# Deferred third-branch product on the vector engine, earlier filler matmuls in the first group, and a two-step signal for the final spread

A Trainium2 kernel in raw Bass, reviewed for correctness before it was run.

## The reference

~~~python
import math
import jax, jax.numpy as jnp
from jax import lax
import numpy as np
D_MODEL = 1024
BATCH = 1
SEQ = 512
DEPTH = 2
ROPE_THETA = 10000.0
NORM_EPS = 1e-6
BRANCH_W = D_MODEL // 2
N_BRANCH = 3
GLA_HEADS = 4
GLA_DV = BRANCH_W // GLA_HEADS
GLA_DK = GLA_DV // 2
GLA_RANK = 16
GLA_TAU = 16.0
GLA_CHUNK = 64
GLA_QK_W = GLA_HEADS * GLA_DK
DIFF_HEADS = 4
DIFF_D = BRANCH_W // (2 * DIFF_HEADS)
DIFF_QK_W = DIFF_HEADS * 2 * DIFF_D
DIFF_QBLOCK = 128
DIL_HEADS = 8
DIL_HD = BRANCH_W // DIL_HEADS
DIL_W = DIL_HEADS * DIL_HD
DIL_PATTERNS = ((128, 1), (512, 4), (2048, 16))
DIL_QBLOCK = 64
IN_SPLITS = (
    GLA_QK_W, GLA_QK_W, BRANCH_W, BRANCH_W, GLA_RANK, GLA_RANK,
    DIFF_QK_W, DIFF_QK_W, BRANCH_W, BRANCH_W,
    DIL_W, DIL_W, BRANCH_W, BRANCH_W,
    N_BRANCH * D_MODEL,
)
IN_COLS = sum(IN_SPLITS)
kernel_name = "hybrid_gla_diff_dilated_encoder"
def rms_norm(x, g):
    xf = x.astype(jnp.float32)
    y = xf * lax.rsqrt(jnp.mean(xf * xf, axis=-1, keepdims=True) + NORM_EPS)
    return (y * g.astype(jnp.float32)).astype(x.dtype)
def rope_tables(seq, dim):
    inv = 1.0 / (ROPE_THETA ** (jnp.arange(0, dim, 2, dtype=jnp.float32) / dim))
    ang = jnp.arange(seq, dtype=jnp.float32)[:, None] * inv[None, :]
    return jnp.cos(ang), jnp.sin(ang)
def apply_rope(x, cos, sin):
    x1, x2 = jnp.split(x.astype(jnp.float32), 2, axis=-1)
    return jnp.concatenate([x1 * cos - x2 * sin, x2 * cos + x1 * sin], axis=-1).astype(x.dtype)
def split_points():
    pts, acc = [], 0
    for s in IN_SPLITS[:-1]:
        acc += s
        pts.append(acc)
    return pts
def gla_one_direction(q, k, v, log_a):
    B, H, S, DK = q.shape
    DV = v.shape[-1]
    C = GLA_CHUNK
    N = S // C
    q = q.reshape(B, H, N, C, DK)
    k = k.reshape(B, H, N, C, DK)
    v = v.reshape(B, H, N, C, DV)
    b = jnp.cumsum(log_a.reshape(B, H, N, C, DK), axis=3)
    b_last = b[:, :, :, -1:, :]
    q_hat = q * jnp.exp(b)
    k_hat = k * jnp.exp(-b)
    tri = jnp.tril(jnp.ones((C, C), dtype=bool))
    att = jnp.where(tri, jnp.einsum('bhncd,bhnjd->bhncj', q_hat, k_hat), 0.0)
    o_intra = jnp.einsum('bhncj,bhnje->bhnce', att, v)
    k_end = k * jnp.exp(b_last - b)
    upd = jnp.einsum('bhncd,bhnce->nbhde', k_end, v)
    decay = jnp.moveaxis(jnp.exp(b_last[:, :, :, 0, :]), 2, 0)[..., None]
    def step(state, inp):
        d, u = inp
        return d * state + u, state
    _, s_in = lax.scan(step, jnp.zeros((B, H, DK, DV), q.dtype), (decay, upd))
    o_inter = jnp.einsum('bhncd,nbhde->bhnce', q_hat, s_in)
    return (o_intra + o_inter).reshape(B, H, S, DV)
def diff_attention(q, k, v, lam):
    B, H, _, S, d = q.shape
    nb = S // DIFF_QBLOCK
    qb = jnp.moveaxis(q.reshape(B, H, 2, nb, DIFF_QBLOCK, d), 3, 0)
    scale = d ** -0.5
    def block(qblk):
        s = jnp.einsum('bhtqd,bhtkd->bhtqk', qblk, k, preferred_element_type=jnp.float32) * scale
        p = jax.nn.softmax(s, axis=-1)
        w = p[:, :, 0] - lam * p[:, :, 1]
        return jnp.einsum('bhqk,bhke->bhqe', w.astype(v.dtype), v)
    o = lax.map(block, qb)
    return jnp.moveaxis(o, 0, 2).reshape(B, H, S, 2 * d)
def dilated_window_attention(q, k, v, dilation, half):
    B, H, S, hd = q.shape
    Sr = S // dilation
    bq = math.gcd(DIL_QBLOCK, Sr)
    nb = Sr // bq
    L = bq + 2 * half
    def to_classes(t):
        return t.reshape(B, H, Sr, dilation, hd).transpose(0, 1, 3, 2, 4)
    qc, kc, vc = to_classes(q), to_classes(k), to_classes(v)
    pad = ((0, 0), (0, 0), (0, 0), (half, half), (0, 0))
    kp = jnp.pad(kc, pad)
    vp = jnp.pad(vc, pad)
    idx = (jnp.arange(nb) * bq)[:, None] + jnp.arange(L)[None, :]
    kb = kp[:, :, :, idx, :]
    vb = vp[:, :, :, idx, :]
    qb = qc.reshape(B, H, dilation, nb, bq, hd)
    s = jnp.einsum('bhrnqd,bhrnld->bhrnql', qb, kb, preferred_element_type=jnp.float32) * (hd ** -0.5)
    rel = jnp.arange(L)[None, :] - half - jnp.arange(bq)[:, None]
    src = idx[:, None, :] - half
    valid = (jnp.abs(rel) <= half)[None] & (src >= 0) & (src < Sr)
    s = jnp.where(valid, s, -1e30)
    lse = jax.nn.logsumexp(s, axis=-1)
    p = jnp.exp(s - lse[..., None])
    o = jnp.einsum('bhrnql,bhrnld->bhrnqd', p.astype(v.dtype), vb)
    o = o.reshape(B, H, dilation, Sr, hd).transpose(0, 1, 3, 2, 4).reshape(B, H, S, hd)
    lse = lse.reshape(B, H, dilation, Sr).transpose(0, 1, 3, 2).reshape(B, H, S)
    return o, lse
def hybrid_layer(x, layer, cos_b, sin_b, cos_c, sin_c, norm_g, w_in, gla_gate_up, gla_gate_b,
                 gla_norm_g, diff_lambda, diff_norm_g, w_branch, w_out):
    B, S, _ = x.shape
    f32 = jnp.float32
    h = rms_norm(x, norm_g)
    proj = jnp.einsum('bsd,dc->bsc', h, w_in)
    (a_q, a_k, a_v, a_g, a_lf, a_lb,
     b_q, b_k, b_v, b_g,
     c_q, c_k, c_v, c_g, merge) = jnp.split(proj, split_points(), axis=-1)
    def heads(t, n):
        return t.reshape(B, S, n, -1).transpose(0, 2, 1, 3)
    qa = heads(a_q, GLA_HEADS).astype(f32) * (GLA_DK ** -0.5)
    ka = heads(a_k, GLA_HEADS).astype(f32)
    va = heads(a_v, GLA_HEADS).astype(f32)
    la_f = heads(jax.nn.log_sigmoid((a_lf @ gla_gate_up[0] + gla_gate_b[0]).astype(f32)) / GLA_TAU, GLA_HEADS)
    la_b = heads(jax.nn.log_sigmoid((a_lb @ gla_gate_up[1] + gla_gate_b[1]).astype(f32)) / GLA_TAU, GLA_HEADS)
    flip = lambda t: jnp.flip(t, axis=2)
    o_a = gla_one_direction(qa, ka, va, la_f) + flip(gla_one_direction(flip(qa), flip(ka), flip(va), flip(la_b)))
    o_a = rms_norm(o_a.transpose(0, 2, 1, 3), gla_norm_g).reshape(B, S, BRANCH_W).astype(x.dtype)
    y_a = o_a * jax.nn.silu(a_g)
    qb = apply_rope(b_q.reshape(B, S, DIFF_HEADS, 2, DIFF_D).transpose(0, 2, 3, 1, 4), cos_b, sin_b)
    kb = apply_rope(b_k.reshape(B, S, DIFF_HEADS, 2, DIFF_D).transpose(0, 2, 3, 1, 4), cos_b, sin_b)
    vb = heads(b_v, DIFF_HEADS)
    lam_init = 0.8 - 0.6 * math.exp(-0.3 * layer)
    dl = diff_lambda.astype(f32)
    lam = jnp.exp(jnp.sum(dl[0] * dl[1])) - jnp.exp(jnp.sum(dl[2] * dl[3])) + lam_init
    o_b = diff_attention(qb, kb, vb, lam)
    o_b = rms_norm(o_b.transpose(0, 2, 1, 3), diff_norm_g) * (1.0 - lam_init)
    y_b = o_b.reshape(B, S, BRANCH_W).astype(x.dtype) * jax.nn.silu(b_g)
    qc = apply_rope(heads(c_q, DIL_HEADS), cos_c, sin_c)
    kc = apply_rope(heads(c_k, DIL_HEADS), cos_c, sin_c)
    vc = heads(c_v, DIL_HEADS)
    outs, lses = [], []
    for window, dil in DIL_PATTERNS:
        o_g, lse_g = dilated_window_attention(qc, kc, vc, dil, window // (2 * dil))
        outs.append(o_g)
        lses.append(lse_g)
    wts = jax.nn.softmax(jnp.stack(lses, axis=0), axis=0)
    o_c = jnp.einsum('gbhs,gbhsd->bhsd', wts, jnp.stack(outs, axis=0).astype(f32))
    y_c = o_c.transpose(0, 2, 1, 3).reshape(B, S, BRANCH_W).astype(x.dtype) * jax.nn.silu(c_g)
    y = jnp.stack([y_a, y_b, y_c], axis=2)
    z = jnp.einsum('bsgw,gwd->bsgd', y, w_branch)
    gates = jax.nn.sigmoid(merge.reshape(B, S, N_BRANCH, D_MODEL))
    mixed = jnp.sum(gates * z, axis=2)
    return x + jnp.einsum('bsd,de->bse', mixed, w_out)
def setup_inputs(seed: int = 0) -> dict:
    key = jax.random.key(seed)
    ks = jax.random.split(key, 12)
    nrm = jax.random.normal
    return {
        "x": nrm(ks[0], (BATCH, SEQ, D_MODEL), jnp.float32),
        "norm_g": 1.0 + 0.02 * nrm(ks[1], (DEPTH, D_MODEL), jnp.float32),
        "w_in": nrm(ks[2], (DEPTH, D_MODEL, IN_COLS), jnp.float32) * D_MODEL ** -0.5,
        "gla_gate_up": nrm(ks[3], (DEPTH, 2, GLA_RANK, GLA_QK_W), jnp.float32) * GLA_RANK ** -0.5,
        "gla_gate_b": 0.02 * nrm(ks[4], (DEPTH, 2, GLA_QK_W), jnp.float32),
        "gla_norm_g": 1.0 + 0.02 * nrm(ks[5], (DEPTH, GLA_DV), jnp.float32),
        "diff_lambda": 0.1 * nrm(ks[6], (DEPTH, 4, DIFF_D), jnp.float32),
        "diff_norm_g": 1.0 + 0.02 * nrm(ks[7], (DEPTH, 2 * DIFF_D), jnp.float32),
        "w_branch": nrm(ks[8], (DEPTH, N_BRANCH, BRANCH_W, D_MODEL), jnp.float32) * BRANCH_W ** -0.5,
        "w_out": nrm(ks[9], (DEPTH, D_MODEL, D_MODEL), jnp.float32) * D_MODEL ** -0.5,
        "final_norm_g": 1.0 + 0.02 * nrm(ks[10], (D_MODEL,), jnp.float32),
    }
def reference(x, norm_g, w_in, gla_gate_up, gla_gate_b, gla_norm_g, diff_lambda, diff_norm_g,
              w_branch, w_out, final_norm_g):
    S = x.shape[1]
    cos_b, sin_b = rope_tables(S, DIFF_D)
    cos_c, sin_c = rope_tables(S, DIL_HD)
    for layer in range(DEPTH):
        x = hybrid_layer(x, layer, cos_b, sin_b, cos_c, sin_c, norm_g[layer], w_in[layer],
                         gla_gate_up[layer], gla_gate_b[layer], gla_norm_g[layer],
                         diff_lambda[layer], diff_norm_g[layer], w_branch[layer], w_out[layer])
    return rms_norm(x, final_norm_g)
_drawn_inputs = setup_inputs
def setup_inputs(seed=0):
    import zlib
    import numpy as np
    out = dict(_drawn_inputs(seed))
    spreads = {}
    factors = {'gla_gate_b': 8.0, 'gla_norm_g': 6.054, 'diff_norm_g': 8.0, 'final_norm_g': 2.918}
    for name, (base, spread) in spreads.items():
        noise = np.random.default_rng([zlib.crc32(name.encode()), seed]).standard_normal(out[name].shape)
        drawn = base * np.exp(spread * noise) if base else spread * noise
        out[name] = __import__('jax').numpy.asarray(drawn.astype(out[name].dtype))
    for name, factor in factors.items():
        out[name] = (out[name] * factor).astype(out[name].dtype)
    return out
~~~

## The kernel before

This version passed the check below.

Parts that the change does not touch are left out, as marked.

~~~python
import math
from contextlib import ExitStack
import numpy as np
import concourse.bass as bass
from concourse import mybir
F32 = mybir.dt.float32
F32R = mybir.dt.float32r
U32 = mybir.dt.uint32
ACT = mybir.ActivationFunctionType
ALU = mybir.AluOpType
AX_X = mybir.AxisListType.X
P = 128
DEPTH, S, D = 2, 512, 1024
KT = D // P
QB = S // P
NG = 4
DK, DV = 64, 128
RANK = 16
CH = 64
NC = S // CH
HD = 64
THETA, EPS = 10000.0, 1e-6
PATTERNS = ((128, 1), (512, 4), (2048, 16))
TAU = 16.0
TILES = ["v0", "v1", "v2", "v3", "a", "bq", "bk", "cq", "ck", "ag", "bg", "cg", "m0", "m1", "m2", "m3", "m4", "m5"]
NT = len(TILES)
T = {name: n for n, name in enumerate(TILES)}
UNIT_TILES = TILES[4:]
GU = 3 + len(UNIT_TILES)
ROWS_LAYER = 1 + NG * GU + 12 + 8
BRANCH_ROW, OUT_ROW = 1 + NG * GU, 1 + NG * GU + 12
RAW = 3
LOADS_FIRST = [len([n for n in range(4) if (n + 1) % RAW == s]) for s in range(RAW)]
LOADS_GROUP = [len(range(s, GU, RAW)) for s in range(RAW)]
LOADS_LAYER = [LOADS_FIRST[s] + NG * LOADS_GROUP[s] + len([c for c in range(3, 20) if (c + 2) % RAW == s]) for s in range(RAW)]
assert sum(LOADS_LAYER) == ROWS_LAYER
SLOT = [1, 2, 0, 3, 0, 1, 2, 3, 0, 1, 2, 3, 0, 1, 2, 0, 3]
VALUES = ["bv", "cv", "av"]
assert len(SLOT) == GU and (GU - 3) % RAW == 2
SPLIT = 4
OUT_SLOT = [3, 1, 2, 0]
BRANCH_SLOTS = 3
LAYER_TILES = 1 + NG * NT + 24 + 8
BRANCH_TILE, OUT_TILE = 1 + NG * NT, 1 + NG * NT + 24
FILLERS = ["cg", "m0", "m1", "m2", "m3", "m4", "m5"]
BY_DVE = ["ag", "bg", "cg"]
BY_ACT = [n for n in TILES if n not in BY_DVE]
C_GA, C_GD, C_LI, C_DL, NPAR = 0, 1, 2, 4, 260
# ... lines 49 to 87 left out
def build(nc, x_d, w_d, par_d, up_d, gain_d, cos_d, sin_d, lmask_d, cmask_d, gmask_d, ident_d, out_d, gate_d, xkeep_d):
    with ExitStack() as ctx:
        def sb(name, shape, dt=F32):
            return ctx.enter_context(nc.sbuf_tensor(name, shape, dt))
        def bank(name):
            return ctx.enter_context(nc.psum_tensor(name, [P, S], F32))
        def sig(name, per, credit=0):
            return Signal(ctx.enter_context(nc.semaphore(name)), per, credit)
# ... lines 96 to 111 left out
        with nc.sbuf_tensor("group", [P, 3 * NG, S], F32) as group:
            pass
        yl = sb("yl", [P, 3 * NG, S], F32R)
        v = group[:, 0:3, :].rearrange("p a s -> p (a s)").rearrange("p (b c) -> p b c", b=QB)
        sg = group[:, 3:6, :]
        cum = group[:, 6, :]
        rest = group[:, 7, :]
# ... lines 119 to 152 left out
        turn = [bank("turn0"), bank("turn1")]
        obank, mbank = bank("obank"), bank("mbank")
        zbanks = score + turn + [obank, mbank]
        s_x = [sig(f"s_x{n}", 16) for n in range(4)]
        s_const = sig("s_const", 16 * 6)
# ... lines 158 to 172 left out
        turn_done = sig("turn_done", 12)
        out_done = sig("out_done", 5)
        act_free = sig("act_free", len(BY_ACT) * NG, 2)
        xsq_done = sig("xsq_done", KT)
# ... lines 177 to 207 left out
        t_ready = sig("t_ready", KT)
        hl_ready = sig("hl_ready", KT)
        cum_ready = sig("cum_ready", 1)
        a_read = sig("a_read", 1)
        b_rotated = sig("b_rotated", 1)
        b_parts = sig("b_parts", 1)
        att_ready = sig("att_ready", 1)
        state_ready = sig("state_ready", 1)
        max_ready = sig("max_ready", 16)
        w_ready = sig("w_ready", 12)
        y_read = sig("y_read", 3, 1)
        sq_low_done = sig("sq_low_done", 2)
        s_mean = sig("s_mean", 0)
        dve_grp = sig("dve_grp", 35)
        ab_normed = sig("ab_normed", 1)
        yl_ready = sig("yl_ready", 3 * NG)
        z_read = sig("z_read", 24, 6)
        mixed = sig("mixed", 8, 2)
        dve_mix = sig("dve_mix", 24)
        x_ready = sig("x_ready", 8, 8)
        out_ready = sig("out_ready", 5)
        std_done = sig("std_done", 1)
        inv_done = sig("inv_done", 1)
        spread = sig("spread", 1)
        split_done = sig("split_done", ROWS_LAYER, RAW)
        yh_ab = sig("yh_ab", 2 * NG)
        c_rotated = sig("c_rotated", 1)
        c_parts = sig("c_parts", 1)
        pool_grp = sig("pool_grp", 3)
        out_pool = sig("out_pool", 3)
        pool_high = sig("pool_high", ROWS_LAYER)
        swapped = sig("swapped", 2 * 64)
        gstored = [sig(f"gstored{s}", 3 * 16, 16) for s in range(2)]
        x_kept = sig("x_kept", 16)
        x_back = sig("x_back", 16)
        gloaded = [sig(f"gloaded{s}", 4 * 16) for s in range(2)]
        s_out = sig("s_out", 16)
        block = ctx.enter_context(nc.Block())
        def free_of(name, L, i):
            if name in BY_DVE:
                return dve_free.at(L, len(BY_DVE) * i + (BY_DVE.index(name) + 1))
            return act_free.at(L, len(BY_ACT) * i + (BY_ACT.index(name) + 1))
        def high_of_y(L, k):
            return yh_ab.at(L, k + 1) if k < 2 * NG else yh_c.at(L, k - 2 * NG + 1)
        tbanks = score + [obank]
        halves = [slice(0, S // 2), slice(S // 2, S)]
        last_out, last_mean = [proj[1], score[0]], [mbank, turn[0]]
        last_r, last_r_copied = [turn[1], obank], [score[1], proj[0]]
        def uh(k):
# ... lines 257 to 270 left out
        def _(sp):
# ... lines 272 to 277 left out
            for L in range(DEPTH):
                sp.wait_ge(*y_read.at(L * NG, 0))
                sp.dma_start(par[:, :], par_d[L, :, 0:C_DL]).then_inc(s_par.sem, 16)
                sp.wait_ge(*gstored[0].at(L * NG, 0))
# ... lines 282 to 312 left out
        def _(pool):
# ... lines 314 to 332 left out
            for L in range(DEPTH):
# ... lines 334 to 351 left out
                def tiles(i):
                    G = L * NG + i
# ... lines 354 to 401 left out
        def _(act):
# ... lines 403 to 420 left out
            def rsqrt_of_x(n):
                act.wait_ge(*(xsum_done.at(n - 1, 1) if n else xpart_done.at(0, KT)))
                act.activation(rx, mbank[:, :], ACT.Ln, bias=cst[:, 0:1], scale=P / D).then_inc(act_pre.sem, 1)
                act.wait_ge(*act_pre.at(n, 1))
                act.activation(mbank[:, :], rx, ACT.Exp, scale=-0.5).then_inc(xr_done.sem, 1)
                act.activation(rx, rx, ACT.Exp, scale=-0.5).then_inc(rx_ready.sem, 1)
            for e in range(KT):
# ... lines 428 to 435 left out
            for L in range(DEPTH):
# ... lines 437 to 447 left out
                def group(i, first):
                    G = L * NG + i
# ... lines 450 to 454 left out
                    def values_out(b):
                        have(f"v{b}")
                        free(act.activation(v[:, b, :], proj[b % 2][:, 0:3 * P], ACT.Copy, scale=rcol[:, b:b + 1] if first else 1.0))
                    def round_up():
                        act.wait_ge(*s_up.at(G, 16))
                        act.activation(up_high[:, :], up[:, 0:P], ACT.Copy).then_inc(up_rounded.sem, 1)
                    if not first:
                        round_up()
                    if first:
                        act.wait_ge(*rturn_done.at(L, 1))
                        act.activation(rcol[:, :], turn[0][:, 0:S:P], ACT.Copy).then_inc(rcol_ready.sem, 1)
                        act.wait_ge(*rcol_ready.at(L, 1))
                    values_out(0)
                    if first:
                        values_out(1)
                        high_scaled(6, 7)
# ... lines 471 to 478 left out
                    act.activation(qhat, qhat, ACT.Ln, bias=cst[:, 1:2]).then_inc(soft_ready.sem, 1)
                    if not first:
                        values_out(1)
                    def unrotated(m, name):
# ... lines 483 to 491 left out
                    def gla_rows():
# ... lines 493 to 497 left out
                        free(ins)
                    if first:
                        if L:
                            act.wait_ge(*x_kept.at(0, 16))
# ... lines 502 to 528 left out
                    def swap_halves(key):
                        act.wait_ge(*free_of(key, L, i))
                        src, dst = (raw_b, rot_b) if key[0] == "b" else (raw, rot)
                        for a in range(4):
                            b = a ^ 1
                            act.dma_start(dst[32 * a:32 * a + 32, :, :], src[32 * b:32 * b + 32, :, :]).then_inc(swapped.sem, 16)
                    if not first:
                        unrotated(0, "bq")
                    unrotated(1, "bk")
# ... lines 538 to 547 left out
                    def tanh_gate(k, name):
                        have(name)
                        act.activation(sg[:, k, :], proj[T[name] % 2][:, :], ACT.Tanh, scale=0.5).then_inc(tanh_done.sem, 1)
                    def merge_gate(m):
                        have(f"m{m}")
# ... lines 553 to 563 left out
                    def turned(u):
                        act.wait_ge(*turn_done.at(G, u + 1))
                        if u == 4:
                            act.wait_ge(*out_done.at(G, 3))
                        q = (u if u < 4 else (u - 4) // 2) * P
                        act.activation((wt if u < 4 or u % 2 == 0 else wt1)[:, :, q:q + P], turn[u % 2][:, :].rearrange("p (k q) -> p k q", k=QB),
# ... lines 570 to 574 left out
                    for u in range(4):
                        exp(2 * u + 2)
                        exp(2 * u + 3)
                        if u == 0:
                            high_parts(1)
                            act.wait_ge(*out_done.at(G, 1))
                            act.activation(mbank[:, :], obank[:, :], ACT.Square).then_inc(sq_done.sem, 1)
                            act.activation(sq_high, obank[:, :], ACT.Square).then_inc(sq_high_done.sem, 1)
                        turned(u)
# ... lines 584 to 588 left out
                        if u >= 2:
                            merge_gate(u - 2)
                    act.wait_ge(*out_done.at(G, 3))
                    act.activation(sqb[:, :], obank[:, :], ACT.Square).then_inc(sq_done.sem, 1)
                    act.wait_ge(*out_done.at(G, 2))
                    act.activation(sq_high, obank[:, :], ACT.Square).then_inc(sq_high_done.sem, 1)
                    for u in range(4, 10):
                        exp(u + 6)
                        turned(u)
                        if u == 5:
                            merge_gate(2)
                            act.wait_ge(*out_done.at(G, 2))
                            grp.did(act.activation(rr[:, 0, :], mbank[:, :], ACT.Ln, bias=cst[:, 0:1]))
                            act.wait_ge(*out_done.at(G, 4))
                            grp.did(act.activation(rr[:, 1, :], obank[:, :], ACT.Ln, bias=cst[:, 0:1]))
                            grp.last()
# ... lines 605 to 614 left out
                with act.Fori(1, NG) as i:
                    group(i, False)
                act.wait_ge(*y_read.at((L + 1) * NG, 0))
                load_gates(0)
                load_gates(1)
                for k in range(2 * NG, 3 * NG):
                    act.activation(yh[:, k, :], y[:, k, :], ACT.Copy).then_inc(yh_c.sem, 1)
                for d in range(2, KT):
                    act.wait_ge(*mixed.at(L, d - 1))
                    load_gates(d)
                for s in range(2):
                    act.wait_ge(*gloaded[s].at(L + 1, 0))
                for e in range(KT if L + 1 < DEPTH else KT - 1):
                    square_of_x(L + 1, e)
                    if L + 1 < DEPTH:
                        high_unscaled(L + 1, e)
                    elif e < 3:
                        act.wait_ge(*xsq_done.at(DEPTH, e + 1))
                        act.activation(x[:, e, :], x[:, e, :], ACT.Copy, scale=gain_of(DEPTH, e)).then_inc(xg_done.sem, 1)
            act.wait_ge(*xacc_done.at(DEPTH, KT - 6))
            for h, cols in enumerate(halves):
                act.wait_ge(*x_ready.at(DEPTH - 1, KT + h))
                act.activation(six[:, sq_slot(KT - 1), cols], x[:, KT - 1, cols], ACT.Square).then_inc(xsq_done.sem, 1)
                act.wait_ge(*xsum_done.at(DEPTH - 1 + h, 1))
                act.activation(rcol[:, 2 * h:2 * h + 2], last_mean[h][:, 0:2], ACT.Sqrt, bias=cst[:, 0:1], scale=P / D).then_inc(std_done.sem, 1)
                act.wait_ge(*spread.at(h, 1))
                act.activation(rx[:, cols], last_r_copied[h][:, cols], ACT.Copy).then_inc(rx_ready.sem, 1)
        @block.vector
        def _(dve):
            dve.sem_inc(y_read.sem, 1)
            dve.sem_inc(z_read.sem, 6)
            dve.sem_inc(x_ready.sem, 8)
            dve.sem_inc(mixed.sem, 2)
            for t, val in ((att[:, 0, 0:P], 1 / P), (cst[:, 0:1], EPS), (cst[:, 1:2], 1.0),
                           (state[:, :, :], 0.0)):
                last = dve.memset(t, val)
            last.then_inc(s_init.sem, 1)
            dve.wait_ge(*s_init.at(0, 1))
            dve.tensor_copy(mean[:, :], att[:, 0, 0:P]).then_inc(s_mean.sem, 1)
            dve.wait_ge(*s_mean.at(0, 1))
            dve.memset(att[:, :, :], 0.0).then_inc(s_mean.sem, 1)
            dve.wait_ge(*s_mean.at(0, 2))
            def add_square(n, e):
                dve.wait_ge(*xsq_done.at(n, e + 1))
                if e >= 2:
                    dve.wait_ge(*xacc_done.at(n, e - 1))
                dve.tensor_tensor(six[:, 0, :], six[:, 0, :], six[:, sq_slot(e), :], ALU.add).then_inc(xacc_done.sem, 1)
            def low_unscaled(n, e):
                dve.wait_ge(*uh_ready.at(n, e + 1))
# ... lines 664 to 666 left out
            def normed(n, k, dst):
                return dve.scalar_tensor_tensor(dst, x[:, k, :], gain_of(n, k), mbank[:, :], ALU.mult, ALU.mult)
            for L in range(DEPTH):
                chain = Chain(dve, dve_pre, L)
# ... lines 671 to 686 left out
                dve.tensor_copy(low[rows, :], turn[1][rows, :]).then_inc(low_rounded.sem, 1)
                dve.wait_ge(*low_rounded.at(L, 1))
                dve.tensor_tensor(low[more, :], turn[1][rows, :], low[rows, :].bitcast(F32), ALU.subtract).then_inc(low_ready.sem, 1)
                dve.wait_ge(*s_const.at(1, 0))
                apart(dve)
                def lambda_sums():
                    dve.wait_ge(*s_par.at(L, 32))
                    dl = gstage[:, 0, 0:4 * HD].rearrange("p (n d) -> p n d", n=4)
                    apart(dve)
                    chain.did(dve.tensor_tensor_reduce(junk[:, :], dl[:, 0, :], dl[:, 1, :], 1.0, 0.0, ALU.mult, ALU.add, sc[:, 0:1]))
                    chain.last()
                    apart(dve)
                    chain.did(dve.tensor_tensor_reduce(junk[:, :], dl[:, 2, :], dl[:, 3, :], 1.0, 0.0, ALU.mult, ALU.add, sc[:, 1:2]))
                def lambda_scales():
                    dve.wait_ge(*lam_exp.at(L, 1))
                    chain.did(dve.tensor_tensor(sc[:, 2:3], sc[:, 1:2], sc[:, 0:1], ALU.subtract))
                    chain.last()
                    chain.did(dve.tensor_tensor(sc[:, 2:3], sc[:, 2:3], par[:, C_LI:C_LI + 1], ALU.subtract))
                    chain.did(dve.tensor_scalar(sc[:, 3:4], par[:, C_GA:C_GA + 1], 0.5, None, ALU.mult))
                    chain.did(dve.tensor_scalar(sc[:, 4:5], par[:, C_GD:C_GD + 1], par[:, C_LI + 1:C_LI + 2], 0.5, ALU.mult, ALU.mult))
                    chain.last()
                    chain.close()
                    apart(dve)
                def group(i, first):
                    G = L * NG + i
                    grp = Chain(dve, dve_grp, G)
                    dve.wait_ge(*up_rounded.at(G, 1))
                    dve.tensor_tensor(up_low[:, :], up[:, 0:P], up_high[:, :].bitcast(F32), ALU.subtract).then_inc(up_ready.sem, 1)
                    dve.wait_ge(*wt_ready.at(G, 0))
                    def have(name):
                        dve.wait_ge(*tile_done.at(L, i * NT + (T[name] + 2)))
                    def free(ins):
                        return ins.then_inc(dve_free.sem, 1)
                    dve.wait_ge(*gate_done.at(G, 1))
                    dve.tensor_scalar(rest, turn[0][:, :], up[:, P:P + 1], 0.0, ALU.add, ALU.min).then_inc(min_done.sem, 1)
                    dve.wait_ge(*soft_ready.at(G, 1))
                    grp.did(dve.tensor_tensor(rest, rest, qhat, ALU.subtract))
                    grp.last()
                    f, b = slice(0, DK), slice(DK, P)
                    grp.did(dve.tensor_tensor_scan(cum[f, :], cmask[f, :], rest[f, :], 0.0, ALU.mult, ALU.add))
                    grp.did(dve.tensor_tensor_scan(cum[b, ::-1], cmask[b, ::-1], rest[b, ::-1], 0.0, ALU.mult, ALU.add))
                    grp.last()
                    cumc = cum.rearrange("p (n c) -> p n c", n=NC)
                    grp.did(dve.tensor_copy(total[f, :], cumc[f, :, CH - 1]))
                    grp.did(dve.tensor_copy(total[b, :], cumc[b, :, 0]))
                    grp.last()
                    dve.tensor_tensor(rest.rearrange("p (n c) -> p n c", n=NC),
                                      total[:, :].unsqueeze(2).to_broadcast([P, NC, CH]), cumc, ALU.subtract).then_inc(cum_ready.sem, 1)
                    if first:
                        lambda_sums()
                    dve.wait_ge(*free_of("a", L, i))
# ... lines 738 to 749 left out
                    ins.then_inc(b_parts.sem, 1)
                    if first:
                        lambda_scales()
                    def silu(k, name):
                        dve.wait_ge(*tanh_done.at(G, k + 1))
                        free(dve.scalar_tensor_tensor(sg[:, k, :], sg[:, k, :], 1.0, proj[T[name] % 2][:, :], ALU.add, ALU.mult))
                    silu(0, "ag")
                    dve.wait_ge(*glaatt_done.at(G, 1))
# ... lines 758 to 781 left out
                    def update(n):
                        return (mbank if n % 2 else turn[1])[:, (n // 2) * DV:(n // 2 + 1) * DV]
                    for n in range(NC - 1):
                        r = NC - 1 - n
# ... lines 786 to 815 left out
                    for u in range(1, 4):
                        weights(u)
                        if u == 1:
                            dve.wait_ge(*sq_done.at(G, 1))
                            dve.wait_ge(*sq_high_done.at(G, 1))
                            dve.tensor_tensor(sq_low, mbank[:, :], sq_high.bitcast(F32), ALU.subtract).then_inc(sq_low_done.sem, 1)
                            dve.scalar_tensor_tensor(y[:, i, :], obank[:, :], sc[:, 3:4], sg[:, 0, :], ALU.mult, ALU.mult).then_inc(y_read.sem, 1)
                        row_max(2 * u + 2)
                        row_max(2 * u + 3)
                        if u == 1:
                            silu(2, "cg")
                    weights(4)
                    row_max(10)
                    dve.wait_ge(*sq_done.at(G, 2))
                    dve.wait_ge(*sq_high_done.at(G, 2))
                    dve.tensor_tensor(sq_low, sqb[:, :], sq_high.bitcast(F32), ALU.subtract).then_inc(sq_low_done.sem, 1)
                    dve.scalar_tensor_tensor(y[:, NG + i, :], obank[:, :], sc[:, 4:5], sg[:, 1, :], ALU.mult, ALU.mult).then_inc(y_read.sem, 1)
                    for u in range(5, 12):
                        weights(u)
                        if u < 10:
                            row_max(u + 6)
                        if u == 8:
                            dve.wait_ge(*r_done.at(G, 1))
                            dve.wait_ge(*y_read.at(G, 2))
                            grp.did(dve.tensor_tensor(y[:, i, :], y[:, i, :], rr[:, 0, :], ALU.mult))
                            dve.tensor_tensor(y[:, NG + i, :], y[:, NG + i, :], rr[:, 1, :], ALU.mult).then_inc(ab_normed.sem, 1)
                    dve.wait_ge(*out_done.at(G, 5))
                    dve.scalar_tensor_tensor(y[:, 2 * NG + i, :], mbank[:, :], 0.5, sg[:, 2, :], ALU.mult, ALU.mult).then_inc(y_read.sem, 1)
                    dve.wait_ge(*y_read.at(G, 3))
                    grp.close()
                group(0, True)
                with dve.Fori(1, NG) as i:
                    group(i, False)
                for k in range(3 * NG):
                    dve.wait_ge(*high_of_y(L, k))
                    dve.tensor_tensor(yl[:, k, :], y[:, k, :], yh[:, k, :].bitcast(F32), ALU.subtract).then_inc(yl_ready.sem, 1)
                mix = Chain(dve, dve_mix, L)
                for d in range(KT):
                    dve.wait_ge(*gloaded[d % 2].at(L, 16 * (d // 2 + 1)))
                    for g in range(3):
                        zt = 3 * d + g
                        dve.wait_ge(*tile_done.at(L, BRANCH_TILE + zt + 1))
                        if g == 0 and d:
                            dve.wait_ge(*mixed.at(L, d))
                        dst = za[:, 0, :] if g == 0 else za[:, 1, :]
                        if g == 2:
                            mix.last()
                        dve.scalar_tensor_tensor(dst, gates[:, d % 2, g, :], 1.0, zbanks[zt % 6][:, :], ALU.add, ALU.mult).then_inc(z_read.sem, 1)
                        if g == 1:
                            dve.wait_ge(*z_read.at(L, zt + 1))
                            mix.did(dve.tensor_tensor(za[:, 0, :], za[:, 0, :], za[:, 1, :], ALU.add))
                    dve.wait_ge(*z_read.at(L, 3 * d + 3))
                    mix.did(dve.tensor_tensor(hh[:, d, :], za[:, 0, :], za[:, 1, :], ALU.add))
                    mix.did(dve.tensor_tensor(za[:, 0, :], za[:, 0, :], za[:, 1, :], ALU.add))
                    mix.last()
                    dve.tensor_tensor(hl[:, d, :], za[:, 0, :], hh[:, d, :].bitcast(F32), ALU.subtract).then_inc(mixed.sem, 1)
                mix.close()
                dve.wait_ge(*x_back.at(L, 16))
# ... lines 874 to 890 left out
            def last_normed(h, *tiles):
                dve.wait_ge(*spread.at(h, 1))
                dve.wait_ge(*x_ready.at(DEPTH - 1, KT + h))
                for k in tiles:
# ... lines 895 to 904 left out
        def _(pe):
            pe.sem_inc(tile_done.sem, LAYER_TILES)
            pe.wait_ge(*s_mean.at(0, 1))
            def x_mean_rest(n):
                pe.wait_ge(*xacc_done.at(n, KT - 2))
                pe.matmul(mbank[:, :], mean[:, :].bitcast(F32), six[:, sq_slot(0), :], start=True, stop=False)
            def x_mean_last(n):
                pe.wait_ge(*xsq_done.at(n, KT))
                pe.matmul(mbank[:, :], mean[:, :].bitcast(F32), six[:, sq_slot(KT - 1), :], start=False, stop=True).then_inc(xsum_done.sem, 1)
            def x_mean_part(k):
                pe.wait_ge(*xsq_done.at(0, k + 1))
                last = pe.matmul(mbank[:, :], mean[:, :].bitcast(F32), six[:, sq_slot(k), :], start=(k == 0), stop=(k == KT - 1))
                last.then_inc(xpart_done.sem, 1)
                return last
# ... lines 919 to 924 left out
            for L in range(DEPTH):
# ... lines 926 to 966 left out
                def group(i, first):
                    G = L * NG + i
# ... lines 969 to 983 left out
                    filled = 0
                    def fill(steps):
                        nonlocal filled
                        while steps:
# ... lines 988 to 991 left out
                    def x_high(k):
                        return uh(k) if first else hh[:, k, :]
                    def x_low(k):
                        return ul(k) if first else hl[:, k, :]
                    def gate():
                        pe.wait_ge(*up_ready.at(G, 1))
                        pe.matmul(turn[0][:, :], up_high[:, :], low[:, :], start=True, stop=False)
                        pe.matmul(turn[0][:, :], up_low[:, :], low[:, :], start=False, stop=True).then_inc(gate_done.sem, 1)
                    if not first:
                        arrived(2)
                    for b in range(2 if first else 0, QB):
                        bank_free(b)
                        for k in range(KT):
# ... lines 1005 to 1008 left out
                        if b == 0:
                            gate()
                    if first:
                        pe.wait_ge(*low_ready.at(L, 1))
                        pe.wait_ge(*rcol_ready.at(L, 1))
                        gate()
                    if first:
                        pe.wait_ge(*hh_ready.at(L, KT))
                        pe.wait_ge(*hl_ready.at(L, KT))
# ... lines 1018 to 1031 left out
                    for n in range(NC):
                        r = slice(CH * (n % 2), CH * (n % 2) + CH)
                        dst = (mbank if n % 2 else turn[1])[:, (n // 2) * DV:(n // 2 + 1) * DV]
                        last = pe.matmul(dst, kend[r, n // 2, :], v[r, n // 2, 0:DV], start=(n < 2), stop=(n >= NC - 2), skip_group_check=True)
                    last.then_inc(upd_done.sem, 1)
# ... lines 1037 to 1046 left out
                            pe.wait_ge(*copied[1].at(G, 64))
                        n, b = p // 4, p % 4
                        q = slice(P * b, P * b + P)
                        for head in range(2):
                            pe.matmul(score[head][:, :], yh[:, q_of(n, head), q], yh[:, high_of(n, head), :], start=True, stop=False)
                            pe.matmul(score[head][:, :], yh[:, q_of(n, head), q], yh[:, low_of(n, head), :], start=False, stop=True).then_inc(score_done.sem, 1)
                    def turn_weights(u):
                        pe.wait_ge(*w_ready.at(G, u + 1))
                        if u >= 2:
                            pe.wait_ge(*wt_ready.at(G, u - 1))
                        for k in range(QB):
                            last = pe.transpose(turn[u % 2][:, P * k:P * k + P], w[:, u % 2, P * k:P * k + P], ident[:, :])
                        last.then_inc(turn_done.sem, 1)
                    def values(ready, done, *products):
                        pe.wait_ge(*wt_ready.at(G, ready))
                        for k in range(QB):
                            for dst, cols, weights in products:
                                last = pe.matmul(dst, v[:, k, cols], weights[:, k, :], start=(k == 0), stop=(k == QB - 1))
                        last.then_inc(done.sem, 1)
                    def mean_of(dst, n):
                        pe.wait_ge(*sq_low_done.at(G, n))
                        pe.matmul(dst[:, :], mean[:, :], sq_high, start=True, stop=False)
                        pe.matmul(dst[:, :], mean[:, :], sq_low, start=False, stop=True).then_inc(out_done.sem, 1)
                    scores(0)
                    fill(4)
                    scores(1)
                    fill(5)
                    pe.wait_ge(*state_ready.at(G, 1))
                    for b in range(QB):
                        t = slice(P * b, P * b + P)
                        pe.matmul(obank[:, t], v[:, b, 0:DV], attsum[:, t], start=(b == 0), stop=False, skip_group_check=True)
                        for n in (2 * b, 2 * b + 1):
                            t = slice(CH * n, CH * n + CH)
                            last = pe.matmul(obank[:, t], state[:, n, :], qhat[:, t], start=False, stop=(n == NC - 1), skip_group_check=True)
                    last.then_inc(out_done.sem, 1)
                    turn_weights(0)
                    for u in range(1, 4):
                        scores(u + 1)
                        fill(5)
                        if u == 1:
                            mean_of(mbank, 1)
                        turn_weights(u)
                    fill(3)
                    values(4, out_done, (obank[:, :], slice(P, 2 * P), wt))
                    for u in range(4, 10):
                        if u % 2 == 0:
                            scores(u // 2 + 3)
                        fill(3 if u in (5, 7) else 4)
                        turn_weights(u)
                        if u == 5:
                            pe.wait_ge(*y_read.at(G, 2))
                            mean_of(obank, 2)
                    fill(4)
                    turn_weights(10)
                    turn_weights(11)
                    fill(3)
                    assert filled == KT * len(FILLERS)
                    pe.wait_ge(*r_done.at(G, 1))
                    values(12, out_done, (mbank[0:HD, :], slice(2 * P, 2 * P + HD), wt),
                           (mbank[HD:P, :], slice(2 * P + HD, 3 * P), wt1))
                group(0, True)
                with pe.Fori(1, NG) as i:
                    group(i, False)
                with pe.Fori(0, 2) as half:
                    for c in range(6):
                        pe.wait_ge(*split_done.at(L, half * 6 + (BRANCH_ROW + c + 1)))
                        for is_low in range(2):
                            for zt in (2 * c, 2 * c + 1):
                                if not is_low:
                                    pe.wait_ge(*z_read.at(L, half * 12 + (zt - 5)))
                                for k in range(NG):
                                    n, b = (4 * zt + k) % 8, NG * (zt % 3) + k
                                    if zt < 3:
                                        pe.wait_ge(*(yl_ready.at(L, b + 1) if is_low else high_of_y(L, b)))
                                    for a in (wh,) if is_low else (wh, wl):
                                        last = pe.matmul(zbanks[zt % 6][:, :], a[:, SLOT[c % BRANCH_SLOTS], n, :], (yl if is_low else yh)[:, b, :],
                                                         start=(k == 0 and a is wh and not is_low), stop=(k == NG - 1 and is_low == 1))
                                if is_low:
                                    last.then_inc(tile_done.sem, 1)
# ... lines 1126 to 1134 left out
                    if e >= 2:
                        pe.wait_ge(*split_done.at(L, OUT_ROW + e + 1))
                        pe.wait_ge(*x_ready.at(L, e - 1))
                    product(proj[e % 2][:, :], OUT_SLOT[e % SPLIT], range(KT) if e >= 2 else [KT - 1]).then_inc(tile_done.sem, 1)
            def last_product(h, ks):
                for k in ks:
                    for a, b in ((wh, hh), (wh, hl), (wl, hh)):
                        last = pe.matmul(last_out[h][:, halves[h]], a[:, OUT_SLOT[(KT - 1) % SPLIT], k, :], b[:, k, halves[h]],
                                         start=(k == 0 and a is wh and b is hh), stop=(k == KT - 1 and a is wl))
                return last
            def last_square_sum(h, slot, first):
                for n in range(2):
                    t = slice(P * (2 * h + n), P * (2 * h + n) + P)
                    last = pe.matmul(last_mean[h][:, n:n + 1], six[:, slot, t], mean[:, 0:1].bitcast(F32), start=first and n == 0, stop=not first and n == 1,
                                     skip_group_check=True)
                return last
            def last_spread(h):
                pe.wait_ge(*inv_done.at(h, 1))
                for dst in (last_r[h], last_r_copied[h]):
                    for n in range(2):
                        t = slice(P * (2 * h + n), P * (2 * h + n) + P)
                        last = pe.matmul(dst[:, t], rcol[:, 2 * h + n:2 * h + n + 1].to_broadcast([P, P]), ident[:, :], start=(n == 0), stop=(n == 1),
                                         skip_group_check=True)
                last.then_inc(spread.sem, 1)
            pe.wait_ge(*split_done.at(DEPTH - 1, OUT_ROW + KT))
            pe.wait_ge(*x_ready.at(DEPTH - 1, KT - 2))
            last_product(0, range(KT)).then_inc(tile_done.sem, 1)
            last_product(1, range(KT // 4))
            pe.wait_ge(*xacc_done.at(DEPTH, KT - 2))
            for h in range(2):
                last_square_sum(h, sq_slot(0), True)
            last_product(1, range(KT // 4, KT // 2))
            pe.wait_ge(*xsq_done.at(DEPTH, KT))
            last_square_sum(0, sq_slot(KT - 1), False).then_inc(xsum_done.sem, 1)
            last_product(1, range(KT // 2, KT - 1))
            last_spread(0)
            last_product(1, [KT - 1]).then_inc(tile_done.sem, 1)
            pe.wait_ge(*xsq_done.at(DEPTH, KT + 1))
            last_square_sum(1, sq_slot(KT - 1), False).then_inc(xsum_done.sem, 1)
            last_spread(1)
def tables():
    half = HD // 2
    inv = (1.0 / THETA ** (np.arange(0, HD, 2, dtype=np.float32) / HD)).astype(np.float32)
    ang = np.arange(S, dtype=np.float32)[:, None] * inv[None, :]
    lane = np.arange(P) % half
    sign = np.where(np.arange(P) % HD < half, -1.0, 1.0).astype(np.float32)
    cos = np.cos(ang)[:, lane].T
# ... lines 1182 to 1247 left out
def kernel(x, norm_g, w_in, gla_gate_up, gla_gate_b, gla_norm_g, diff_lambda, diff_norm_g, w_branch, w_out, final_norm_g):
# ... lines 1249 to 1263 left out
    args = [nc.dram_tensor(n, a.shape, mybir.dt.from_np(a.dtype), kind="ExternalInput").ap() for n, a in arrays.items()]
    out = nc.dram_tensor("out_t", (P, KT, S), F32, kind="ExternalOutput").ap()
    gate_scratch = nc.dram_tensor("gate_scratch", (3 * KT, P, S), F32, kind="Internal").ap()
    x_scratch = nc.dram_tensor("x_scratch", (P, KT, S), F32, kind="Internal").ap()
# ... lines 1268 to 1271 left out
~~~

## The change

The change takes stalls out of group boundaries and out of the kernel's tail. The vector engine no longer ends a group waiting for the dilated-attention output. That product moves to the start of the next group, and for the last group it moves behind the eight low-part subtractions of branches A and B. The first group issues three filler steps before its first scores, and `spread` now counts each destination, so the vector engine can start final normalisation while the second copy is still being written.

~~~diff
--- before.py
+++ after.py
@@ -227,9 +227,9 @@
         x_ready = sig("x_ready", 8, 8)
         out_ready = sig("out_ready", 5)
         std_done = sig("std_done", 1)
         inv_done = sig("inv_done", 1)
-        spread = sig("spread", 1)
+        spread = sig("spread", 2)
         split_done = sig("split_done", ROWS_LAYER, RAW)
         yh_ab = sig("yh_ab", 2 * NG)
         c_rotated = sig("c_rotated", 1)
         c_parts = sig("c_parts", 1)
@@ -636,9 +636,9 @@
                 act.wait_ge(*x_ready.at(DEPTH - 1, KT + h))
                 act.activation(six[:, sq_slot(KT - 1), cols], x[:, KT - 1, cols], ACT.Square).then_inc(xsq_done.sem, 1)
                 act.wait_ge(*xsum_done.at(DEPTH - 1 + h, 1))
                 act.activation(rcol[:, 2 * h:2 * h + 2], last_mean[h][:, 0:2], ACT.Sqrt, bias=cst[:, 0:1], scale=P / D).then_inc(std_done.sem, 1)
-                act.wait_ge(*spread.at(h, 1))
+                act.wait_ge(*spread.at(h, 2))
                 act.activation(rx[:, cols], last_r_copied[h][:, cols], ACT.Copy).then_inc(rx_ready.sem, 1)
         @block.vector
         def _(dve):
             dve.sem_inc(y_read.sem, 1)
@@ -706,11 +706,18 @@
                     chain.did(dve.tensor_scalar(sc[:, 4:5], par[:, C_GD:C_GD + 1], par[:, C_LI + 1:C_LI + 2], 0.5, ALU.mult, ALU.mult))
                     chain.last()
                     chain.close()
                     apart(dve)
+                def third_branch(i):
+                    G = L * NG + i
+                    dve.wait_ge(*out_done.at(G, 5))
+                    dve.scalar_tensor_tensor(y[:, 2 * NG + i, :], mbank[:, :], 0.5, sg[:, 2, :], ALU.mult, ALU.mult).then_inc(y_read.sem, 1)
+                    dve.wait_ge(*y_read.at(G, 3))
                 def group(i, first):
                     G = L * NG + i
                     grp = Chain(dve, dve_grp, G)
+                    if not first:
+                        third_branch(i - 1)
                     dve.wait_ge(*up_rounded.at(G, 1))
                     dve.tensor_tensor(up_low[:, :], up[:, 0:P], up_high[:, :].bitcast(F32), ALU.subtract).then_inc(up_ready.sem, 1)
                     dve.wait_ge(*wt_ready.at(G, 0))
                     def have(name):
@@ -838,16 +845,15 @@
                             dve.wait_ge(*r_done.at(G, 1))
                             dve.wait_ge(*y_read.at(G, 2))
                             grp.did(dve.tensor_tensor(y[:, i, :], y[:, i, :], rr[:, 0, :], ALU.mult))
                             dve.tensor_tensor(y[:, NG + i, :], y[:, NG + i, :], rr[:, 1, :], ALU.mult).then_inc(ab_normed.sem, 1)
-                    dve.wait_ge(*out_done.at(G, 5))
-                    dve.scalar_tensor_tensor(y[:, 2 * NG + i, :], mbank[:, :], 0.5, sg[:, 2, :], ALU.mult, ALU.mult).then_inc(y_read.sem, 1)
-                    dve.wait_ge(*y_read.at(G, 3))
                     grp.close()
                 group(0, True)
                 with dve.Fori(1, NG) as i:
                     group(i, False)
                 for k in range(3 * NG):
+                    if k == 2 * NG:
+                        third_branch(NG - 1)
                     dve.wait_ge(*high_of_y(L, k))
                     dve.tensor_tensor(yl[:, k, :], y[:, k, :], yh[:, k, :].bitcast(F32), ALU.subtract).then_inc(yl_ready.sem, 1)
                 mix = Chain(dve, dve_mix, L)
                 for d in range(KT):
@@ -1066,8 +1072,10 @@
                     def mean_of(dst, n):
                         pe.wait_ge(*sq_low_done.at(G, n))
                         pe.matmul(dst[:, :], mean[:, :], sq_high, start=True, stop=False)
                         pe.matmul(dst[:, :], mean[:, :], sq_low, start=False, stop=True).then_inc(out_done.sem, 1)
+                    if first:
+                        fill(3)
                     scores(0)
                     fill(4)
                     scores(1)
                     fill(5)
@@ -1098,9 +1106,9 @@
                             mean_of(obank, 2)
                     fill(4)
                     turn_weights(10)
                     turn_weights(11)
-                    fill(3)
+                    fill(0 if first else 3)
                     assert filled == KT * len(FILLERS)
                     pe.wait_ge(*r_done.at(G, 1))
                     values(12, out_done, (mbank[0:HD, :], slice(2 * P, 2 * P + HD), wt),
                            (mbank[HD:P, :], slice(2 * P + HD, 3 * P), wt1))
@@ -1154,9 +1162,9 @@
                     for n in range(2):
                         t = slice(P * (2 * h + n), P * (2 * h + n) + P)
                         last = pe.matmul(dst[:, t], rcol[:, 2 * h + n:2 * h + n + 1].to_broadcast([P, P]), ident[:, :], start=(n == 0), stop=(n == 1),
                                          skip_group_check=True)
-                last.then_inc(spread.sem, 1)
+                    last.then_inc(spread.sem, 1)
             pe.wait_ge(*split_done.at(DEPTH - 1, OUT_ROW + KT))
             pe.wait_ge(*x_ready.at(DEPTH - 1, KT - 2))
             last_product(0, range(KT)).then_inc(tile_done.sem, 1)
             last_product(1, range(KT // 4))
~~~

## The check

The check is the build for the chip, then a run in the instruction-level simulator with its race detector on. The run must end, and the outputs must be finite and agree with the reference within bounds. The ways it can end:

A. it passes
B. a data race: two accesses to the same memory (SBUF, PSUM or DRAM) that nothing orders, a PSUM bank conflict among them
C. a semaphore race: a wait that different increments can meet, or an increment or clear that is not ordered with a wait and can change what the wait sees
D. deadlock or hang: instructions wait on each other for ever, whether the build finds the cycle, the simulator stops, or the run times out
E. NaN or inf turns up in an output or on the way
F. wrong values: finite, but they differ from the reference by more than the check allows
G. a read of memory that was never written or still holds another tile's data, or an access out of bounds
H. the build refuses the kernel: no space, an operand or instruction that the hardware rules do not allow, or a check of the builder such as low-precision accumulation
I. the chip stops the program with an error

## The review, before the run

**Deferred `third_branch`, groups 1 to 3.** Inside the loop the DVE instruction order is unchanged: weights of group i-1, wait `out_done.at(G, 5)`, product, wait `y_read.at(G, 3)`, then `up_low`. Only the back edge moves. `y_read` still rises A, B, C per group, so `y_read.at(G, 2)` at u == 8 keeps its meaning. `grp` never counted this product, so `dve_grp` stays at 35. `mbank` and `sg[:, 2, :]` keep their order against the next group, because `up_ready` still follows the product. Safe.

**Deferred `third_branch`, last group.** This place deserves the least trust. `group` is opened and closed at once, and `yl = sb("yl", [P, 3 * NG, S], F32R)` follows with the same byte size, so `yl` lies over `group`. The map is:
- `v` is `group[:, 0:3, :]`, which is `yl[:, 0:3, :]`.
- `sg` is `group[:, 3:6, :]`, so `sg[:, 2, :]` is `yl[:, 5, :]`.

Before the change, DVE waited for `out_done.at(G, 5)` and finished the product before the subtractions that write `yl[:, k, :]`. Now k = 0..7 are written first, behind only `high_of_y(L, k)`, which is `yh_ab`. Two orderings are lost:
1. PE's last `values(12, out_done, ...)` reads `v[:, k, cols]` from `yl` slots 0 to 2. The DVE writes of `yl[:, 0..2, :]` no longer wait for it. `yh_ab` needs the normalised A and B rows (`ab_normed`, u == 8) and a free `yh`, which PE last reads in `scores(7)`. Neither implies that `values(12)` has ended. After `weights(11)` DVE runs straight into these writes, while PE still has transposes 10 and 11 and the values to do.
2. At k = 5 the subtraction overwrites `sg[:, 2, :]`, which `third_branch(NG - 1)` reads at k = 8. The value is then a rounding residue instead of the gate. No `yl_ready` wait separates this write and read on DVE. The Trainium skill's "VectorE: DVE Perf Modes" says same-engine order alone does not make a read-after-write safe.

The pool code for `yh_ab` is not shown. If it waits for `out_done` 5, the first race closes but the second remains, with wrong data. If it waits for `y_read.at((L + 1) * NG, 0)`, DVE and pool block each other.

**`mbank` after the last group.** Branch tile zt = 5 reuses it, but PE first waits for `yl_ready.at(L, 12)` at zt = 2, which follows the product. Safe.

**ACT at layer end.** `yh_c` waits for `y_read.at((L + 1) * NG, 0)`, and DVE issues that product before waiting for `yh_c`. There is no cycle on this side.

**Filler counts.** First group: 3 + 4 + 5 + 15 + 3 + 22 + 4 + 0 = 56 = 8 × 7. Other groups are unchanged. The shift starts m1 (step 16) in the u = 1 fill, before `turn_weights(1)`; formerly it started at u = 2. m1 needs `silu(2, "cg")`, hence ACT's tanh of cg. If that hidden call follows `turned(0)`, all is well; after `turned(1)` it would be a cycle. m2 needs `merge_gate(0)`, m3 needs `merge_gate(1)` and m4 needs `merge_gate(2)`. These rest on `turn_weights(2)`, `(3)` and `(5)`, each already issued. m5 still starts at u = 9.

**`spread`.** Two increments per half come from PE in order. DVE waits for 1 and 3, ACT for 2 and 4. `last_r` (`turn[1]`, `obank`) and `last_r_copied` (`score[1]`, `proj[0]`) are different banks, so DVE reading the first while PE writes the second does not collide. Safe.

**Shapes and numerics.** `i - 1` runs 0..2, so `y[:, 2 * NG + i, :]` stays in bounds. The arithmetic itself is unchanged.

The overlaid buffer decides it: the detector should see `yl` writes unordered with the `v` reads, or with the `sg` read.

Chances: A 4%, B 70%, C 2%, D 13%, E 1%, F 8%, G 1%, H 1%, I 0%.

Forecast: B.

## The result

The version failed with a data race.

~~~text
RaceCondition: Single-core race (core 0)
READ(group) without proper synchronization with prior op WRITE(yl) which is DVE instruction #437, but this READ is only synchronized with DVE instructions through #436.
Prior Instruction I-3812 : DVE TensorTensor wait:S[yh_ab]>=1 out=[dt.float32r@yl_set:[[6144, 128], [1, 512]]] in=[dt.float32@y_set:[[6144, 128], [1, 512]], dt.float32@yh_set:[[6144, 128], [1, 512]]] op=AluOpType.subtract  update:S[yl_ready]++1
Current Instruction I-6344 :  PE Matmult wait:S[wt_ready]>=R[PE_tmp_6341] out=[dt.float32@mbank_set:[[512, 64], [1, 512]]] in=[dt.float32@big_set+2048:[[4096, 128], [1, 512]], dt.float32@group_set+256:[[6144, 128], [1, 64]]] start_tensor_calc=True stop_tensor_calc=False tile_size=(128, 64) tile_position=(0, 0) 
~~~

## The repair

A later version passed the same check. Against the failing version:

~~~diff
--- before.py
+++ after.py
@@ -701,28 +701,21 @@
                     dve.wait_ge(*lam_exp.at(L, 1))
                     chain.did(dve.tensor_tensor(sc[:, 2:3], sc[:, 1:2], sc[:, 0:1], ALU.subtract))
                     chain.last()
                     chain.did(dve.tensor_tensor(sc[:, 2:3], sc[:, 2:3], par[:, C_LI:C_LI + 1], ALU.subtract))
                     chain.did(dve.tensor_scalar(sc[:, 3:4], par[:, C_GA:C_GA + 1], 0.5, None, ALU.mult))
                     chain.did(dve.tensor_scalar(sc[:, 4:5], par[:, C_GD:C_GD + 1], par[:, C_LI + 1:C_LI + 2], 0.5, ALU.mult, ALU.mult))
                     chain.last()
                     chain.close()
                     apart(dve)
-                def third_branch(i):
-                    G = L * NG + i
-                    dve.wait_ge(*out_done.at(G, 5))
-                    dve.scalar_tensor_tensor(y[:, 2 * NG + i, :], mbank[:, :], 0.5, sg[:, 2, :], ALU.mult, ALU.mult).then_inc(y_read.sem, 1)
-                    dve.wait_ge(*y_read.at(G, 3))
                 def group(i, first):
                     G = L * NG + i
                     grp = Chain(dve, dve_grp, G)
-                    if not first:
-                        third_branch(i - 1)
                     dve.wait_ge(*up_rounded.at(G, 1))
                     dve.tensor_tensor(up_low[:, :], up[:, 0:P], up_high[:, :].bitcast(F32), ALU.subtract).then_inc(up_ready.sem, 1)
                     dve.wait_ge(*wt_ready.at(G, 0))
                     def have(name):
                         dve.wait_ge(*tile_done.at(L, i * NT + (T[name] + 2)))
                     def free(ins):
                         return ins.then_inc(dve_free.sem, 1)
                     dve.wait_ge(*gate_done.at(G, 1))
                     dve.tensor_scalar(rest, turn[0][:, :], up[:, P:P + 1], 0.0, ALU.add, ALU.min).then_inc(min_done.sem, 1)
@@ -840,25 +833,26 @@
                     for u in range(5, 12):
                         weights(u)
                         if u < 10:
                             row_max(u + 6)
                         if u == 8:
                             dve.wait_ge(*r_done.at(G, 1))
                             dve.wait_ge(*y_read.at(G, 2))
                             grp.did(dve.tensor_tensor(y[:, i, :], y[:, i, :], rr[:, 0, :], ALU.mult))
                             dve.tensor_tensor(y[:, NG + i, :], y[:, NG + i, :], rr[:, 1, :], ALU.mult).then_inc(ab_normed.sem, 1)
+                    dve.wait_ge(*out_done.at(G, 5))
+                    dve.scalar_tensor_tensor(y[:, 2 * NG + i, :], mbank[:, :], 0.5, sg[:, 2, :], ALU.mult, ALU.mult).then_inc(y_read.sem, 1)
+                    dve.wait_ge(*y_read.at(G, 3))
                     grp.close()
                 group(0, True)
                 with dve.Fori(1, NG) as i:
                     group(i, False)
                 for k in range(3 * NG):
-                    if k == 2 * NG:
-                        third_branch(NG - 1)
                     dve.wait_ge(*high_of_y(L, k))
                     dve.tensor_tensor(yl[:, k, :], y[:, k, :], yh[:, k, :].bitcast(F32), ALU.subtract).then_inc(yl_ready.sem, 1)
                 mix = Chain(dve, dve_mix, L)
                 for d in range(KT):
                     dve.wait_ge(*gloaded[d % 2].at(L, 16 * (d // 2 + 1)))
                     for g in range(3):
                         zt = 3 * d + g
                         dve.wait_ge(*tile_done.at(L, BRANCH_TILE + zt + 1))
                         if g == 0 and d:
~~~

## Which parts matter

Each of these was run through the same check:

- only the part of the repair at lines 718 to 719 (from `if not first:`) of the failing version: deadlocked ("DeadlockException: Deadlock detected! / simulate(): machine quiescent with 8 timeline(s) still parked — deadlock: /   core 0 I-2337: parked on SemWait { wait: SyncWait { sync_type: semaphore, id: 123, ant_name: Some("out_done"), wait_mode: sem_ge_reg, wait_value: None, wait_reg: Some("Activation_tmp_2334") }, receive_overhead_ns: 8 }")
- only the part of the repair at lines 849 to 849 (from `grp.close()`) of the failing version: failed with a data race ("RaceCondition: Single-core race (core 0) / WRITE(y) without proper synchronization with prior op WRITE(y) which is DVE instruction #240, but this WRITE is only synchronized with DVE instructions through #239. / Prior Instruction I-3825 : DVE TensorScalarPtr out=[dt.float32@y_set:R[DVE_tmp_3823][[6144, 128], [1, 512]]] in=[dt.float32@mbank_set:[[512, 128], [1, 512]], 0.5, dt.float32@group_set+2560:[[6144, 128], [1, 512]]] op0=AluOpType.mult reverse0=False op1=AluOpType.mult reverse1=False apply_transpose=False is_tensor_scalar_addr=False is_scalar_tensor_")
- only the part of the repair at lines 854 to 855 (from `if k == 2 * NG:`) of the failing version: failed with a data race, as before
- the repair without its part at lines 710 to 714 (from `def third_branch(i):`) of the failing version: passed the check
- the repair without its part at lines 849 to 849 (from `grp.close()`) of the failing version: deadlocked ("DeadlockException: Deadlock detected! / simulate(): machine quiescent with 8 timeline(s) still parked — deadlock: /   core 0 I-2337: parked on SemWait { wait: SyncWait { sync_type: semaphore, id: 123, ant_name: Some("out_done"), wait_mode: sem_ge_reg, wait_value: None, wait_reg: Some("Activation_tmp_2334") }, receive_overhead_ns: 8 }")

## Why

**The overlay.** `group` is opened and closed at once (`with nc.sbuf_tensor("group", ...)` then `pass`), and `yl`, of the same byte size, is allocated next. The tool's message, which sets a READ of `group` against a WRITE of `yl`, confirms that they share bytes. `v` is `group[:, 0:3, :]` and `sg` is `group[:, 3:6, :]`. So `yl` slots 0 to 2 lie on `v`, and slot 5 lies on `sg[:, 2, :]`.

**The lost order.** Before the change, DVE ended every group with `dve.wait_ge(*out_done.at(G, 5))`, the third product and `dve.wait_ge(*y_read.at(G, 3))`. PE's last matmul of `values(12, out_done, ...)` raises that fifth `out_done`. Those waits therefore also kept the `yl` subtractions behind the last group's reads of `v` and `sg`. The change moves the last group's call to `if k == 2 * NG:`, which is k = 8. The subtractions k = 0 to 7 now run behind `high_of_y(L, k)` alone.

**The message.** The write has `wait:S[yh_ab]>=1` and goes to `yl_set` with no offset, which is k = 0 of layer 0. The read starts at `group_set+256` with 64 columns, writes 64 partitions of `mbank` and has `start_tensor_calc=True`. With 2P = 256, that is `v[:, 0, 2P:2P+HD]`, the first product of `values(12)`. Elements 256 to 319 lie inside `yl[:, 0, :]`, which holds elements 0 to 511. PE is ordered with DVE through #436, and the write is #437, the very next one. The write is the prior operation, so in the simulator `v` had already been overwritten when PE read it.

**A second fault on the same path.** At k = 5 the subtraction overwrites `sg[:, 2, :]`, which the deferred product reads at k = 8. No run reports it, because the first race stops the run. The code alone shows it.

**The repair.** It puts the wait, the product and the `y_read` wait back at the end of `group`, before `grp.close()`, and removes both deferred calls. The `out_done` wait puts the `yl` subtractions of the k loop after PE's reads of `v`. The `y_read` wait puts them after the read of `sg`. This is a cure, not a way to quiet the check.

The runs of parts show that no single part suffices.
- Removing only the call after the loop leaves the same race. The late product itself is thus not a party to the reported race; what matters is the missing wait ahead of the `yl` writes.
- Restoring only the inline lines performs products twice and gives another race, a WRITE of `y` against a WRITE of `y`. The surplus `y_read` increments would let `y_read.at(G, 3)` pass early.
- Removing only the call inside `group`, or applying the repair without the inline lines, deadlocks. Groups then raise `y_read` twice instead of three times. With the credit of 1, the count in group 1 can reach only 1 + 2 + 2 = 5, while `y_read.at(G, 2)` stands for 6. In PE's code that wait at u == 5 precedes `mean_of(obank, 2)`, which gives the fourth `out_done`. In ACT's code `out_done.at(G, 4)` is waited for at its own u == 5. On the printed lines ACT waits for PE, and PE waits for an increment that DVE never makes. The wait value is not printed, so the exact wait is not settled.
- Keeping the unused definition of `third_branch` passes, so it is irrelevant.

The `fill` and `spread` edits remain in the version that passed, so they do not by themselves make the check fail.

A smaller repair would call `third_branch(NG - 1)` before the k loop and keep the deferral between groups (not run). Whether that deferral is sound on its own is not settled by any run.

## On a chip

Yes: DVE could overwrite `v` before PE's last values matmuls read it, and in DVE's own program order the gate in `sg[:, 2, :]` is replaced before the last third product uses it, so branch C of the last group would be wrong. This rests on the code's overlay and order of instructions and on the Trainium skill's overview page, which says engines run in parallel and synchronise only through semaphores; no chip run is shown.

## The review in hindsight

The review chose B and named the pair the tool reported: the DVE writes of `yl[:, 0..2, :]` against the `v` reads of `values(12, out_done, ...)`. Two steps decided it. The first was to map `v` and `sg` onto `yl` slots from the allocation of `group`. The second was to ask what still ordered the early `yl` writes once `out_done.at(G, 5)` had moved, ending in "Neither implies that `values(12)` has ended."

It also found the `sg[:, 2, :]` overwrite at k = 5. The remark there that same-engine order does not make a read-after-write safe bears on whether the detector could report this pair as a race; it is not what makes the value wrong. Even with a perfect wait between the two, the product would read a residue instead of the gate, as the review itself had just said.

The filler shift was left conditional ("after `turned(1)` it would be a cycle"). The repaired version keeps that shift and passes, so there was no cycle.

## What to carry to other kernels

When a wait is moved later, list everything that ran behind it, not only the instruction it visibly guarded. Here the wait for a product's input also protected overlaid memory. Where two tensors share bytes, map each slice of one onto the other, and for each early write name the wait that holds it until the last read of those bytes has completed. When an operation that raises a counted semaphore is moved or removed, recount it for every group: here a missing product deadlocked the kernel, and a doubled one gave a race.
